# Prompt stick-breaking attention: fp32 suffix sums from four softplus buffers, with the causal mask applied on the Vector engine

A Trainium2 kernel in raw Bass, reviewed for correctness before it was run.

## The reference

~~~python
import jax, jax.numpy as jnp
from jax import lax
import numpy as np
D_MODEL = 1024
BATCH = 1
SEQ = 512
DEPTH = 2
DEC_BATCH = 8
DEC_SEQ = 1
PAST_LEN = 4096
PAGE_SIZE = 128
GLA_HEADS = 4
GLA_DK = 64
GLA_DV = 128
GLA_GATE_RANK = 16
GLA_TAU = 16.0
GLA_CHUNK = 64
SB_HEADS = 8
SB_HEAD_DIM = 64
SB_QBLOCK = 128
SB_BIAS_INIT = -8.0
N_MEM = 256
MEM_HEADS = 4
MEM_HEAD_DIM = 128
D_FF = 2816
FFN_CONV = 3
EPS = 1e-6
GLA_QK = GLA_HEADS * GLA_DK
GLA_VW = GLA_HEADS * GLA_DV
SB_W = SB_HEADS * SB_HEAD_DIM
MEM_WIDTH = MEM_HEADS * MEM_HEAD_DIM
TOKEN_WIDTH = 512
MIX_WIDTH = TOKEN_WIDTH + MEM_WIDTH
GLA_IN = 2 * GLA_QK + 2 * GLA_VW + GLA_GATE_RANK + MEM_WIDTH
SB_IN = 3 * SB_W + MEM_WIDTH
N_GLA_LAYERS = (DEPTH + 1) // 2
N_SB_LAYERS = DEPTH // 2
kernel_name = 'hybrid_gla_stickbreak_memxattn_convffn_step'
def rmsnorm(x, g):
    xf = x.astype(jnp.float32)
    y = xf * lax.rsqrt(jnp.mean(xf * xf, axis=-1, keepdims=True) + EPS)
    return (y * g.astype(jnp.float32)).astype(x.dtype)
def gla_chunked(q, k, v, log_a):
    B, L, H, DK = q.shape
    DV = v.shape[-1]
    C = GLA_CHUNK
    N = L // C
    def blk(t):
        return t.astype(jnp.float32).reshape(B, N, C, H, t.shape[-1]).transpose(1, 0, 3, 2, 4)
    qc, kc, vc, ac = blk(q), blk(k), blk(v), blk(log_a)
    b = jnp.cumsum(ac, axis=3)
    b_last = b[:, :, :, -1, :]
    q_dec = qc * jnp.exp(b)
    k_dec = kc * jnp.exp(-b)
    k_to_end = kc * jnp.exp(b_last[:, :, :, None, :] - b)
    causal = jnp.tril(jnp.ones((C, C), dtype=bool))
    att = jnp.where(causal, jnp.einsum('nbhck,nbhsk->nbhcs', q_dec, k_dec), 0.0)
    o_intra = jnp.einsum('nbhcs,nbhsv->nbhcv', att, vc)
    def step(S, inp):
        qd, kt, vv, bl = inp
        o_inter = jnp.einsum('bhck,bhkv->bhcv', qd, S)
        S = jnp.exp(bl)[..., None] * S + jnp.einsum('bhck,bhcv->bhkv', kt, vv)
        return S, o_inter
    S0 = jnp.zeros((B, H, DK, DV), jnp.float32)
    S_fin, o_inter = lax.scan(step, S0, (q_dec, k_to_end, vc, b_last))
    o = (o_intra + o_inter).transpose(1, 0, 3, 2, 4).reshape(B, L, H, DV)
    return o, S_fin
def gla_recurrent(q, k, v, log_a, S0):
    def step(S, inp):
        qt, kt, vt, at = inp
        S = jnp.exp(at)[..., None] * S + kt[..., :, None] * vt[..., None, :]
        return S, jnp.einsum('bhk,bhkv->bhv', qt, S)
    xs = tuple(t.astype(jnp.float32).transpose(1, 0, 2, 3) for t in (q, k, v, log_a))
    S, o = lax.scan(step, S0.astype(jnp.float32), xs)
    return o.transpose(1, 0, 2, 3), S
def gla_mixer(z, w_gate_up, b_gate, out_norm, S0):
    B, L, _ = z.shape
    o1 = 2 * GLA_QK
    o2 = o1 + GLA_VW
    o3 = o2 + GLA_VW
    o4 = o3 + GLA_GATE_RANK
    q = z[..., :GLA_QK].reshape(B, L, GLA_HEADS, GLA_DK) * (GLA_DK ** -0.5)
    k = z[..., GLA_QK:o1].reshape(B, L, GLA_HEADS, GLA_DK)
    v = z[..., o1:o2].reshape(B, L, GLA_HEADS, GLA_DV)
    g = z[..., o2:o3]
    gd = z[..., o3:o4]
    mq = z[..., o4:]
    log_a = (jax.nn.log_sigmoid((gd @ w_gate_up + b_gate).astype(jnp.float32)) / GLA_TAU).reshape(B, L, GLA_HEADS, GLA_DK)
    if S0 is None:
        o, S = gla_chunked(q, k, v, log_a)
    else:
        o, S = gla_recurrent(q, k, v, log_a, S0)
    o = rmsnorm(o.astype(z.dtype), out_norm).reshape(B, L, GLA_VW)
    return o * jax.nn.silu(g), mq, S
def stick_breaking(q, k, v, bias, q_pos0):
    B, Lq, H, D = q.shape
    Lk = k.shape[1]
    blk = min(SB_QBLOCK, Lq)
    nb = -(-Lq // blk)
    q = jnp.pad(q, ((0, 0), (0, nb * blk - Lq), (0, 0), (0, 0)))
    scale = D ** -0.5
    bias_f = bias.astype(jnp.float32)[None, :, None, None]
    outs = []
    for bi in range(nb):
        i0 = bi * blk
        end = min(Lk, q_pos0 + i0 + blk)
        kb, vb = k[:, :end], v[:, :end]
        z = jnp.einsum('bqhd,bkhd->bhqk', q[:, i0:i0 + blk], kb, preferred_element_type=jnp.float32) * scale + bias_f
        qpos = q_pos0 + i0 + jnp.arange(blk)
        mask = jnp.arange(end)[None, :] < qpos[:, None]
        log_fail = jnp.where(mask, jax.nn.log_sigmoid(-z), 0.0)
        after = lax.cumsum(log_fail, axis=3, reverse=True) - log_fail
        w = jnp.where(mask, jnp.exp(jax.nn.log_sigmoid(z) + after), 0.0)
        outs.append(jnp.einsum('bhqk,bkhd->bqhd', w.astype(v.dtype), vb))
    return jnp.concatenate(outs, axis=1)[:, :Lq]
def sb_mixer(z, bias, past_k, past_v):
    B, L, _ = z.shape
    q = z[..., :SB_W].reshape(B, L, SB_HEADS, SB_HEAD_DIM)
    k = z[..., SB_W:2 * SB_W].reshape(B, L, SB_HEADS, SB_HEAD_DIM)
    v = z[..., 2 * SB_W:3 * SB_W].reshape(B, L, SB_HEADS, SB_HEAD_DIM)
    mq = z[..., 3 * SB_W:]
    if past_k is None:
        o = stick_breaking(q, k, v, bias, 0)
    else:
        keys = jnp.concatenate([past_k.astype(k.dtype), k], axis=1)
        vals = jnp.concatenate([past_v.astype(v.dtype), v], axis=1)
        o = stick_breaking(q, keys, vals, bias, past_k.shape[1])
    return o.reshape(B, L, SB_W), mq, k, v
def mem_kv(mem, g_norm, w_kv, k_norm):
    B, N, _ = mem.shape
    kv = rmsnorm(mem, g_norm) @ w_kv
    mk = rmsnorm(kv[..., :MEM_WIDTH].reshape(B, N, MEM_HEADS, MEM_HEAD_DIM), k_norm)
    mv = kv[..., MEM_WIDTH:].reshape(B, N, MEM_HEADS, MEM_HEAD_DIM)
    return mk, mv
def mem_attend(mq, mk, mv):
    s = jnp.einsum('blhd,bmhd->bhlm', mq, mk.astype(mq.dtype), preferred_element_type=jnp.float32) * (MEM_HEAD_DIM ** -0.5)
    p = jax.nn.softmax(s, axis=-1)
    return jnp.einsum('bhlm,bmhd->blhd', p.astype(mq.dtype), mv.astype(mq.dtype))
def conv_ffn(h, conv_prev, w_up, conv_w, conv_b, w_down):
    L = h.shape[1]
    up = h @ w_up
    gate, val = up[..., :D_FF], up[..., D_FF:]
    ext = jnp.concatenate([conv_prev.astype(gate.dtype), gate], axis=1)
    acc = conv_b
    for t in range(FFN_CONV):
        acc = acc + ext[:, t:t + L] * conv_w[t]
    y = (jax.nn.silu(acc) * val) @ w_down
    return y, ext[:, ext.shape[1] - (FFN_CONV - 1):]
def layer_tail(x, tok, mq, mk, mv, q_norm, w_o, g_ffn, conv_prev, w_up, conv_w, conv_b, w_down):
    B, L, _ = x.shape
    mqn = rmsnorm(mq.reshape(B, L, MEM_HEADS, MEM_HEAD_DIM), q_norm)
    m_out = mem_attend(mqn, mk, mv).reshape(B, L, MEM_WIDTH)
    x = x + jnp.concatenate([tok, m_out], axis=-1) @ w_o
    y, conv_new = conv_ffn(rmsnorm(x, g_ffn), conv_prev, w_up, conv_w, conv_b, w_down)
    return x + y, conv_new
def setup_inputs(seed: int = 0) -> dict:
    key = jax.random.key(seed)
    ks = jax.random.split(key, 32)
    f32 = jnp.float32
    n_pages = PAST_LEN // PAGE_SIZE
    n_phys = (DEC_BATCH * n_pages * 5) // 4
    def nrm(k, shape, scale):
        return jax.random.normal(k, shape, f32) * scale
    def gain(k, shape):
        return 1.0 + 0.02 * jax.random.normal(k, shape, f32)
    page_table = jax.random.permutation(ks[0], n_phys)[:DEC_BATCH * n_pages].reshape(DEC_BATCH, n_pages).astype(jnp.int32)
    return {
        'x_prompt': nrm(ks[1], (BATCH, SEQ, D_MODEL), 1.0),
        'x_sample': nrm(ks[2], (DEC_BATCH, DEC_SEQ, D_MODEL), 1.0),
        'state_gla': nrm(ks[3], (N_GLA_LAYERS, DEC_BATCH, GLA_HEADS, GLA_DK, GLA_DV), 1.0),
        'cache_sb_k': nrm(ks[4], (N_SB_LAYERS, n_phys, PAGE_SIZE, SB_HEADS, SB_HEAD_DIM), 1.0),
        'cache_sb_v': nrm(ks[5], (N_SB_LAYERS, n_phys, PAGE_SIZE, SB_HEADS, SB_HEAD_DIM), 1.0),
        'cache_mem_k': nrm(ks[6], (DEPTH, DEC_BATCH, N_MEM, MEM_HEADS, MEM_HEAD_DIM), 1.0),
        'cache_mem_v': nrm(ks[7], (DEPTH, DEC_BATCH, N_MEM, MEM_HEADS, MEM_HEAD_DIM), 1.0),
        'state_ffn_conv': nrm(ks[8], (DEPTH, DEC_BATCH, FFN_CONV - 1, D_FF), 1.0),
        'page_table': page_table,
        'mem_prompt': nrm(ks[9], (BATCH, N_MEM, D_MODEL), 1.0),
        'norm_mix': gain(ks[10], (DEPTH, D_MODEL)),
        'w_in_gla': nrm(ks[11], (N_GLA_LAYERS, D_MODEL, GLA_IN), D_MODEL ** -0.5),
        'w_gate_up': nrm(ks[12], (N_GLA_LAYERS, GLA_GATE_RANK, GLA_QK), GLA_GATE_RANK ** -0.5),
        'b_gate': nrm(ks[13], (N_GLA_LAYERS, GLA_QK), 0.01),
        'gla_out_norm': gain(ks[14], (N_GLA_LAYERS, GLA_DV)),
        'w_in_sb': nrm(ks[15], (N_SB_LAYERS, D_MODEL, SB_IN), D_MODEL ** -0.5),
        'sb_bias': SB_BIAS_INIT + 0.1 * jax.random.normal(ks[26], (N_SB_LAYERS, SB_HEADS), f32),
        'mem_norm': gain(ks[16], (DEPTH, D_MODEL)),
        'w_mem_kv': nrm(ks[17], (DEPTH, D_MODEL, 2 * MEM_WIDTH), D_MODEL ** -0.5),
        'mem_q_norm': gain(ks[18], (DEPTH, MEM_HEAD_DIM)),
        'mem_k_norm': gain(ks[19], (DEPTH, MEM_HEAD_DIM)),
        'w_out': nrm(ks[20], (DEPTH, MIX_WIDTH, D_MODEL), MIX_WIDTH ** -0.5),
        'norm_ffn': gain(ks[21], (DEPTH, D_MODEL)),
        'w_ffn_up': nrm(ks[22], (DEPTH, D_MODEL, 2 * D_FF), D_MODEL ** -0.5),
        'ffn_conv_w': nrm(ks[23], (DEPTH, FFN_CONV, D_FF), FFN_CONV ** -0.5),
        'ffn_conv_b': nrm(ks[24], (DEPTH, D_FF), 0.01),
        'w_ffn_down': nrm(ks[25], (DEPTH, D_FF, D_MODEL), D_FF ** -0.5),
    }
def reference(x_prompt, x_sample, state_gla, cache_sb_k, cache_sb_v, cache_mem_k, cache_mem_v, state_ffn_conv, page_table, mem_prompt, norm_mix, w_in_gla, w_gate_up, b_gate, gla_out_norm, w_in_sb, sb_bias, mem_norm, w_mem_kv, mem_q_norm, mem_k_norm, w_out, norm_ffn, w_ffn_up, ffn_conv_w, ffn_conv_b, w_ffn_down):
    x = x_prompt
    p_gla, p_sbk, p_sbv, p_mk, p_mv, p_conv = [], [], [], [], [], []
    conv0 = jnp.zeros((x.shape[0], FFN_CONV - 1, D_FF), x.dtype)
    for i in range(DEPTH):
        j = i // 2
        h = rmsnorm(x, norm_mix[i])
        if i % 2 == 0:
            tok, mq, S = gla_mixer(h @ w_in_gla[j], w_gate_up[j], b_gate[j], gla_out_norm[j], None)
            p_gla.append(S.astype(x.dtype))
        else:
            tok, mq, k, v = sb_mixer(h @ w_in_sb[j], sb_bias[j], None, None)
            p_sbk.append(k)
            p_sbv.append(v)
        mk, mv = mem_kv(mem_prompt, mem_norm[i], w_mem_kv[i], mem_k_norm[i])
        p_mk.append(mk)
        p_mv.append(mv)
        x, c = layer_tail(x, tok, mq, mk, mv, mem_q_norm[i], w_out[i], norm_ffn[i], conv0, w_ffn_up[i], ffn_conv_w[i], ffn_conv_b[i], w_ffn_down[i])
        p_conv.append(c)
    y_prompt = x
    x = x_sample
    db = x.shape[0]
    n_pages = page_table.shape[1]
    s_gla, s_sbk, s_sbv, s_conv = [], [], [], []
    for i in range(DEPTH):
        j = i // 2
        h = rmsnorm(x, norm_mix[i])
        if i % 2 == 0:
            tok, mq, S = gla_mixer(h @ w_in_gla[j], w_gate_up[j], b_gate[j], gla_out_norm[j], state_gla[j])
            s_gla.append(S.astype(state_gla.dtype))
        else:
            past_k = cache_sb_k[j][page_table].reshape(db, n_pages * cache_sb_k.shape[2], SB_HEADS, SB_HEAD_DIM)
            past_v = cache_sb_v[j][page_table].reshape(db, n_pages * cache_sb_v.shape[2], SB_HEADS, SB_HEAD_DIM)
            tok, mq, k, v = sb_mixer(h @ w_in_sb[j], sb_bias[j], past_k, past_v)
            s_sbk.append(k)
            s_sbv.append(v)
        x, c = layer_tail(x, tok, mq, cache_mem_k[i], cache_mem_v[i], mem_q_norm[i], w_out[i], norm_ffn[i], state_ffn_conv[i], w_ffn_up[i], ffn_conv_w[i], ffn_conv_b[i], w_ffn_down[i])
        s_conv.append(c)
    y_sample = x
    return (y_prompt, y_sample,
            jnp.stack(p_gla), jnp.stack(s_gla),
            jnp.stack(p_sbk), jnp.stack(p_sbv), jnp.stack(s_sbk), jnp.stack(s_sbv),
            jnp.stack(p_mk), jnp.stack(p_mv),
            jnp.stack(p_conv), jnp.stack(s_conv))
_drawn_inputs = setup_inputs
def setup_inputs(seed=0):
    import zlib
    import numpy as np
    out = dict(_drawn_inputs(seed))
    spreads = {}
    factors = {'cache_sb_k': 4.305,
     'cache_sb_v': 3.463,
     'b_gate': 8.0,
     'gla_out_norm': 5.961,
     'sb_bias': 8.0,
     'mem_norm': 2.89,
     'mem_q_norm': 8.0,
     'mem_k_norm': 2.885,
     'ffn_conv_b': 8.0,
     'norm_ffn': 2.673}
    for name, (base, spread) in spreads.items():
        noise = np.random.default_rng([zlib.crc32(name.encode()), seed]).standard_normal(out[name].shape)
        drawn = base * np.exp(spread * noise) if base else spread * noise
        out[name] = __import__('jax').numpy.asarray(drawn.astype(out[name].dtype))
    for name, factor in factors.items():
        out[name] = (out[name] * factor).astype(out[name].dtype)
    return out
~~~

## The kernel before

This version passed the check below.

Parts that the change does not touch are left out, as marked.

~~~python
import numpy as np
import concourse.bass as bass
from concourse import mybir
from contextlib import ExitStack
F32 = mybir.dt.float32
F32R = mybir.dt.float32r
I32 = mybir.dt.int32
ACT = mybir.ActivationFunctionType
ALU = mybir.AluOpType
AX = mybir.AxisListType
P = 128
D = 1024
KD = D // P
SEQ, NB = 512, 8
TOK = SEQ + NB
HALF = TOK // 2
TT = SEQ // P
GR = 16
CH = 64
NCH = SEQ // CH
GDK, GDV = 64, 128
NMEM, MT = 256, 2
SBH, SBD = 8, 64
PAGES, PAGE = 32, 128
DFF = 2816
NF = DFF // P
PCOL = 256
EPS = 1e-6
KGROUPS = PAGES // 4
MSC = float(P) ** -0.5
MASKED = -float(2 ** 100)
LNEXP = "natural_log_exp_and_others"
PANELS = 50
MEM0, IN0, V0, OUT0 = 0, 4, 10, 12
CHUNKS = ((0, 8, 16), (8, 8, 28), (16, 6, 40))
PIECES = 2 * PANELS
GIN = ((0, 256, 1024, 1280, 1552, 1808), (0, 256, 512, 768, 1536, 1792))
GV = (512, 1024)
S_IN = ((1552, 1808, 0, 256, 512, 768, 1024, 1280), (1536, 1792, 0, 256, 512, 768, 1024, 1280))
S_PANEL_STEP = ([2, 3, 4, 6, 8, 9, 10, 11, 12, 13, 14, 15, 23, 24, 25, 26, 28, 29, 30, 31] + list(range(34, 56)) + list(range(57, 69))
                + [71, 72, 73, 74, 76, 77, 78, 79, 80, 81, 82, 83, 87, 88, 89, 90])
S_STEPS = 92
S_PANELS = len(S_PANEL_STEP)
S_AT = [2, 2] + [2] * 6 + [3] * 12 + [3] * 4 + [2] * 8 + [4, 3, 2, 2, 1]
S_POS = 37
KV_STEPS = 9 * 7 + 23
KV_AT = [1] * 8 + [1, 1, 1, 0] * 3 + [1] * 4 + [1] * 8 + [1, 1, 1, 0] * 4 + [1] * 8 + [1, 1, 1, 0] * 3 + [1] * 8 + [1, 0] * 4 + [1] * 12 + [1] * 4
# ... lines 48 to 88 left out
def build(nc, I, O):
    ctx = ExitStack()
    with ctx:
        def sb(name, shape, dt=F32):
            return ctx.enter_context(nc.sbuf_tensor(name, shape, dt))
        def sem(name):
            return ctx.enter_context(nc.semaphore(name))
# ... lines 96 to 149 left out
        memD = nc.dram_tensor("mem_normed", (P, 2048), F32, kind="Internal").ap()
        PS = ctx.enter_context(nc.psum_tensor("PS", [P, 8, 512], F32))
# ... lines 152 to 162 left out
        NCC = 4 * NF
# ... lines 164 to 202 left out
        S = hlf[:, 4 * TOK:4 * TOK + 2048].rearrange("p (n j v) -> p n j v", n=8, j=2)
        SS = scr[:, 2080:4128].rearrange("p (b j v) -> p b j v", b=8, j=2)
        kdiag = scr[0:NB, 0:2048].rearrange("p (b n) -> p b n", b=8)
        kS = flat2(actS[0:NB, :, :])[:, 0:512]
        sq_s, sq8, r_s, o_s, lb_s, la_s, e_s, gd_s = (ss[:, 0:64], ss[:, 64:72], ss[:, 72:104], ss[:, 104:136], ss[:, 136:152],
                                                      ss[:, 152:168], ss[:, 168:184], ss[0:GR, 184:192])
        om2 = prod[:, 0:2, :]
        om = flat2(rowsS[:, :, :])
        xmix = ss[:, 0:64]
        ktok = hlf[:, 4 * TOK:4 * TOK + 2048].rearrange("p (t n) -> p t n", t=4)
        SBO = {0: 0, 1: 512, 3: 896, 2: 1024}
        SBW = 1280
        sbz = [scr[:, SBW * p:SBW * p + SBW] for p in range(4)]
        sbt = [ringF[:, SBW * p:SBW * p + SBW] for p in range(2)]
        sb_hi, sb_lo = ([ringR[:, SBW * (a + p):SBW * (a + p) + SBW] for p in range(2)] for a in (2, 4))
        identR, onesR, triR, laterR = (ringR[:, 6 * SBW + P * k:6 * SBW + P * k + P] for k in range(4))
        sb_even = hhf[:, 4 * TOK:4 * TOK + SBW]
        def sbw(h):
            return sbz[h % 4] if h % 2 else sb_even
        def s5(k):
            return scr[:, 3400 + 256 * k:3656 + 256 * k]
        zs, zb, lg, cs = (s5(k).rearrange("p (h g) -> p h g", h=SBH) for k in range(4))
        sp_s = s5(4).rearrange("p (h g) -> p h g", h=SBH)
        wsb = s5(5).rearrange("p (g c) -> p g c", c=32)
        pb = [scr[:, 1024 * p:1024 * p + 1024].rearrange("p (t m) -> p t m", t=4) for p in range(2)]
        pT = [scr[:, 2048 + 1024 * p:3072 + 1024 * p].rearrange("p (m n) -> p m n", m=2) for p in range(2)]
        ext = [scr[:, 522 * p:522 * p + 522] for p in range(2)]
        acc = [scr[:, 1044 + 520 * p:1564 + 520 * p] for p in range(2)]
# ... lines 231 to 243 left out
        k_in = [sem("k_in0"), sem("k_in1")]
        v_in = [sem("v_in0"), sem("v_in1")]
        dense_free = [sem(f"dense_free{n}") for n in range(4)]
        x_in, mem_in, row_in, bc_in, xs_in, gd_in, pt_in, ss_in = (sem(n) for n in ("x_in", "mem_in", "row_in", "bc_in", "xs_in", "gd_in", "pt_in", "ss_in"))
        k_used, v_used, const_ok, half_done, piece_done, whi_ok, wlo_ok, act_step = (sem(n) for n in ("k_used", "v_used", "const_ok", "half_done", "piece_done", "whi_ok", "wlo_ok", "act_step"))
        dve_step, pool_step, sq_ok, sq_used, rstd_ok, htmp_ok, hhi_ok, hl_ok = (sem(n) for n in ("dve_step", "pool_step", "sq_ok", "sq_used", "rstd_ok", "htmp_ok", "hhi_ok", "hl_ok"))
        memr_ok, memh_ok, memhi_ok, memlo_ok, memd_st, memd_in, kss_ok, kr_ok = (sem(n) for n in ("memr_ok", "memh_ok", "memhi_ok", "memlo_ok", "memd_st", "memd_in", "kss_ok", "kr_ok"))
        mk_ok, mem_st, wg_hi_ok, wg_ok, mq_ok, ln_ok, eb_ok, ked_ok = (sem(n) for n in ("mk_ok", "mem_st", "wg_hi_ok", "wg_ok", "mq_ok", "ln_ok", "eb_ok", "ked_ok"))
        kee_ok, ke_ok, qk_ok, att_done, att_out, att_ok, keT_ok, kv_done = (sem(n) for n in ("kee_ok", "ke_ok", "qk_ok", "att_done", "att_out", "att_ok", "keT_ok", "kv_done"))
        st_ok, o_done, o_out, eg_ok, mixf_ok, mixhi_ok, sc_done, mx_ok = (sem(n) for n in ("st_ok", "o_done", "o_out", "eg_ok", "mixf_ok", "mixhi_ok", "sc_done", "mx_ok"))
        pe_ok, pn_ok, sbc_ok, po_done, pohi_ok, po_out, ga_ok, gc_ok = (sem(n) for n in ("pe_ok", "pn_ok", "sbc_ok", "po_done", "pohi_ok", "po_out", "ga_ok", "gc_ok"))
        ge_ok, acthi_ok, act_ok, tail_st, z_done, z_read, zl_ok, spr_ok = (sem(n) for n in ("ge_ok", "acthi_ok", "act_ok", "tail_st", "z_done", "z_read", "zl_ok", "spr_ok"))
        sphi_ok, r_done, zr_ok, splo_ok, w_ok, sbo_done, sbhi_ok, kt_st = (sem(n) for n in ("sphi_ok", "r_done", "zr_ok", "splo_ok", "w_ok", "sbo_done", "sbhi_ok", "kt_st"))
        y_st, state_st, s_rcopy, s_sum_done, s_ev, s_sq, s_r, s_h = (sem(n) for n in ("y_st", "state_st", "s_rcopy", "s_sum_done", "s_ev", "s_sq", "s_r", "s_h"))
        s_ln, s_la, s_e, s_kd, s_sc, s_smx_ok, s_sme, s_smn = (sem(n) for n in ("s_ln", "s_la", "s_e", "s_kd", "s_sc", "s_smx_ok", "s_sme", "s_smn"))
        s_SS, s_o_even, s_g, s_mix, s_acc, s_silu, s_act, s_st = (sem(n) for n in ("s_SS", "s_o_even", "s_g", "s_mix", "s_acc", "s_silu", "s_act", "s_st"))
        qcol_ok, bz_ok, bl_ok, bcs_ok, bzr_ok, bw_ok, bom_ok, bf_done = (sem(n) for n in ("qcol_ok", "bz_ok", "bl_ok", "bcs_ok", "bzr_ok", "bw_ok", "bom_ok", "bf_done"))
        br_done, bq_done, xhi_ok, xlo_ok = (sem(n) for n in ("br_done", "bq_done", "xhi_ok", "xlo_ok"))
        B4, B5, B6 = (Bank(b, sem(f"full{b}"), sem(f"free{b}")) for b in (4, 5, 6))
        def rows_bank(n):
            return 4 if n % 2 else 5
        def sums_bank(n):
            return 6 if n % 2 else 7
        def results_read(eng, n):
            eng.wait_ge(s_ev, (n + 1) // 2)
            if n >= 2:
                B6.read(eng, ("sum", n - 1 if n % 2 == 0 else n - 2))
        FULL, PROMPT = (0, TOK), (0, SEQ)
        HL_BASE = (0, 8, 12, 20, 28, 32)
# ... lines 273 to 305 left out
        UPS = [j for f0, nf, j0 in CHUNKS for j in range(j0, j0 + nf)]
# ... lines 307 to 317 left out
        def _(pe):
# ... lines 319 to 384 left out
            def slot(r):
                pe.wait_ge(s_in[r % 4], 16 * (r // 4 + 1))
                return sring[r % 4]
            def rows(r, src, n, k0=0, nk=None, first=True, last_=True):
                nk = nk or src.shape[1]
                if first and n % 2:
# ... lines 391 to 398 left out
                last.then_inc(s_free[r % 4], 1)
            def sums(n, by_token=False):
                if n % 2:
                    B4.read(pe, ("row", n))
# ... lines 403 to 408 left out
                if by_token:
                    mm(PS[0:NB, b, 0:PCOL], selb[:, :], rowsS[:, n % 2, :], start=True, stop=True).then_inc(s_sum_done, 1)
                    return
                for c in range(2):
# ... lines 413 to 689 left out
            def in_projection(l):
                B = (B4, B6) if l == 0 else (B5, B5)
# ... lines 692 to 709 left out
                def between():
                    i = cursor.pos % 4
                    if l == 0 and i < 2:
                        B4.put(pe, ("gate", i))
                        mm(PS[:, 4, :], wgu[:, P * i:P * i + P], gdT, start=True, stop=True).then_inc(B4.full, 1)
                    norm_sums(("mq", l, cursor.pos % 4 if l == 0 else (cursor.pos - S_POS - 96) % 4), [B5] if l else [B6], 1, cuts(PROMPT))
                    after_piece()
# ... lines 717 to 826 left out
            def sb_prompt():
                pe.wait_ge(k_used, 64)
                pe.wait_ge(bom_ok, NB)
                for b in range(4):
                    pe.wait_ge(dense_free[b], pl.dense[b])
                def key_rows(t):
                    tr_unit((B5, B6)[t % 2], ("ktok", t), [(P * j, zT[:, 4 + j, P * t:P * t + P]) for j in range(4)])
                def scores(h):
                    j, r = h // 2, 64 * (h % 2)
                    if h:
                        pe.wait_ge(z_read, h)
                    for kc in range(TT):
                        w = SEQ - P * kc
                        mm(PSf[:, SBO[kc]:SBO[kc] + w], zT[r:r + 64, 4 + j, P * kc:P * kc + P],
                           zT[r:r + 64, j, P * kc:SEQ], start=True, stop=False)
                        last = mm(PSf[:, SBO[kc]:SBO[kc] + P], identR, laterR, start=False, stop=True)
                    last.then_inc(z_done, 1)
                def suffix_sums(h):
                    pe.wait_ge(splo_ok, h + 1)
                    if h:
                        pe.wait_ge(zr_ok, h)
                    parts_ = (sb_hi[h % 2], sb_lo[h % 2])
                    for kc in range(TT):
                        w = SEQ - P * kc
                        o = 2048 + SBO[kc]
                        for x in parts_:
                            last = mm(PSf[:, o:o + w], triR, x[:, SBO[kc]:SBO[kc] + w], start=(x is parts_[0]),
                                      stop=(kc == TT - 1 and x is parts_[1]))
                        for k2 in range(kc + 1, TT):
                            w2 = SEQ - P * k2
                            for x in parts_:
                                last = mm(PSf[:, o + P * (k2 - kc):o + P * (k2 - kc) + w2], onesR,
                                          x[:, SBO[k2]:SBO[k2] + w2], start=False, stop=(k2 == TT - 1 and x is parts_[1]))
                    last.then_inc(r_done, 1)
                def values(p):
                    pe.wait_ge(w_ok, 2 * p + 2)
                    if p:
                        pe.wait_ge(hl_ok, HL_BASE[4] + p)
                    for kc in range(TT):
                        w = SEQ - P * kc
                        for h in (2 * p, 2 * p + 1):
                            r = 64 * (h % 2)
                            last = mm(PS[r:r + 64, 3, P * kc:SEQ], vT[:, kc, SBD * h:SBD * h + SBD],
                                      sbw(h)[:, SBO[kc]:SBO[kc] + w], start=(kc == 0), stop=(kc == TT - 1))
                    last.then_inc(sbo_done, 1)
                pe.wait_ge(sbc_ok, 1)
                scores(0)
                key_rows(0)
                key_rows(1)
                scores(1)
                key_rows(2)
                key_rows(3)
                scores(2)
                pe.wait_ge(B5.free, B5.n)
                pe.wait_ge(B6.free, B6.n)
                for h in range(SBH):
                    suffix_sums(h)
                    if h + 3 < SBH:
# ... lines 885 to 889 left out
            def mem_scores(h):
                if h == 0:
                    pe.wait_ge(z_read, SBH)
                elif h == 1:
                    pe.wait_ge(hl_ok, HL_BASE[4] + 4)
# ... lines 895 to 901 left out
            def mem_prompt_sb():
                mem_scores(1)
                pe.wait_ge(zr_ok, SBH)
                for a in range(4):
                    pe.wait_ge(pn_ok, 4 + a + 1)
# ... lines 907 to 958 left out
        def _(sp):
# ... lines 960 to 1011 left out
            def sample_panel(r):
# ... lines 1013 to 1017 left out
                dst = flat2(sring[s]).rearrange("p (k n) -> p k n", n=n)[:, 0:src.shape[1], :]
                sp.dma_start(dst, src).then_inc(s_in[s], 16)
            def pages(cache, ring, arrived, n):
                b, g = n // KGROUPS, n % KGROUPS
# ... lines 1022 to 1056 left out
            for r in range(2, 4):
                sample_panel(r)
            sp.dma_start(knorm[:, :, :], I["mem_k_norm"].rearrange("(a l) d -> a l d", a=1).to_broadcast((P, 2, P))).then_inc(bc_in, 16)
            sp.dma_start(sbb[:, :], I["sb_bias"].to_broadcast((P, SBH))).then_inc(bc_in, 16)
            sp.dma_start(pt[:, :], I["page_table"].rearrange("(a b) n -> a (b n)", a=1)).then_inc(pt_in, 16)
            g, r, kn, vn = 2, 4, 0, 0
# ... lines 1063 to 1111 left out
        def _(pool):
            steps = Steps(pool, pool_step)
            gp = nc.gpsimd
            gp.memset(ident[:, :], 0.0).then_inc(pool_step, 1)
            gp.memset(ones[:, :], 1.0).then_inc(pool_step, 1)
            gp.memset(tri[:, :], 1.0).then_inc(pool_step, 1)
            gp.memset(keepp[:, :, :], 1.0).then_inc(pool_step, 1)
            gp.memset(eps[:, :], EPS).then_inc(pool_step, 1)
            gp.memset(sel[:, :], 0.0).then_inc(pool_step, 1)
            gp.memset(selb[:, :], 0.0).then_inc(pool_step, 1)
            gp.memset(selm[:, :, :, :], 0.0).then_inc(pool_step, 1)
            gp.memset(hS[:, :, :], 0.0).then_inc(pool_step, 1)
            gp.memset(mixS[:, :, :], 0.0).then_inc(pool_step, 1)
            gp.memset(later[:, :], 0.0).then_inc(pool_step, 1)
            steps.n = 11
            pool.wait_ge(pool_step, 11)
            af = gp.affine_select
            steps.link(af(out=ident[:, :], in_=ident[:, :], compare_op=ALU.not_equal, fill=1.0, base=0, pattern=[[-1, P]], channel_multiplier=1))
            gp.memset(st[:, 100:101], 0.0).then_inc(const_ok, 1)
            steps.link(af(out=tri[:, :], in_=tri[:, :], compare_op=ALU.is_ge, fill=0.0, base=0, pattern=[[-1, P]], channel_multiplier=1))
            steps.link(af(out=later[:, :], in_=later[:, :], compare_op=ALU.is_gt, fill=MASKED, base=0, pattern=[[1, P]], channel_multiplier=-1))
# ... lines 1133 to 1139 left out
            steps.link(af(out=selm[:, :, :, :], in_=selm[:, :, :, :], compare_op=ALU.not_equal, fill=1.0, base=0,
                          pattern=[[-1, 4], [-16, 2], [-36, 4]], channel_multiplier=1))
            gp.memset(st[:, 101:102], 0.0).then_inc(const_ok, 1)
            pool.wait_ge(memr_ok, 1)
            pool.dma_start(memD, flat2(memR)).then_inc(memd_st, 16)
            def low_part(g, h):
                n = 4 * g + h
                src, w = half_src(g // PANELS, g % PANELS, h)
                pool.wait_ge(whi_ok, n + 1)
                gp.tensor_tensor(part_as(n, 1, src, w), src, part_as(n, 0, src, w), ALU.subtract).then_inc(wlo_ok, 1)
            def gla_masks():
                for h in range(4):
                    pool.wait_ge(att_out, h + 1)
                    steps.link(af(out=att[:, h], in_=att[:, h], compare_op=ALU.is_ge, fill=0.0, base=0,
                                  pattern=[[0, TT], [1, P]], channel_multiplier=-1))
                    a = att[:, h].rearrange("p t (c n) -> p t c n", c=2)
                    af(out=a, in_=a, compare_op=ALU.is_ge, fill=0.0, base=0, pattern=[[0, TT], [-CH, 2], [0, CH]],
                       channel_multiplier=1).then_inc(att_ok, 1)
            def sb_lows():
                flat = lambda ap: ap.rearrange("t h d -> t (h d)")
                B5.read(pool, ("ktok", 2))
                B6.read(pool, ("ktok", 3))
                pool.dma_start(flat(O["sb_kp"][0, 0]).rearrange("(t p) n -> p t n", p=P), ktok).then_inc(kt_st, 16)
                pool.dma_start(flat(O["sb_vp"][0, 0]).rearrange("(t p) n -> p t n", p=P), vT).then_inc(kt_st, 16)
                for h in range(SBH):
                    pool.wait_ge(sphi_ok, h + 1)
                    gp.tensor_tensor(sb_lo[h % 2], sbt[h % 2], sb_hi[h % 2], ALU.subtract).then_inc(splo_ok, 1)
            for g in range(2 * PANELS):
                l, j = g // PANELS, g % PANELS
                for h in range(4):
                    low_part(g, h)
                    if j == OUT0 and h == 1:
                        if l == 0:
                            gla_masks()
                        else:
                            sb_lows()
                if j == 6:
                    pool.wait_ge(mk_ok, l + 1)
                    for b in (2, 3):
                        pool.wait_ge(dense_free[b], dense_uses(l, "mem", b))
                    pool.dma_start(O["mem_k"][l, 0].rearrange("(t p) h d -> p t (h d)", p=P), memK).then_inc(mem_st, 16)
                    pool.dma_start(O["mem_v"][l, 0].rearrange("(t p) h d -> p t (h d)", p=P), memV).then_inc(mem_st, 16)
                if j == 48:
                    B5.read(pool, ("tail", l, 5))
                    for rows, c, n in ((memB[0:2 + NB, :], 0, 2048), (tail_row(l, 4), 2048, 512), (tail_row(l, 5), 2560, 256)):
                        pool.dma_start(O["conv_p"][l, 0, :, c:c + n], rows[0:2, :]).then_inc(tail_st, 16)
                        pool.dma_start(O["conv_s"][l, :, 1, c:c + n], rows[2:2 + NB, :]).then_inc(tail_st, 16)
                    pool.dma_start(O["conv_s"][l, :, 0, :], I["state_ffn_conv"][l, :, 1, :]).then_inc(tail_st, 16)
# ... lines 1188 to 1194 left out
            pool.wait_ge(mem_st, 64)
            pool.wait_ge(kt_st, 32)
            pool.wait_ge(tail_st, 224)
            pool.wait_ge(y_st, 80)
            pool.wait_ge(memd_st, 16)
        RSTD_USERS = ([(memr_ok, 1), (hl_ok, 8)] + [(mq_ok, h + 1) for h in range(4)] + [(hl_ok, HL_BASE[1] + h + 1) for h in range(4)]
                      + [(hl_ok, HL_BASE[2] + 8), (hl_ok, HL_BASE[3] + 8)] + [(mq_ok, 4 + h + 1) for h in range(4)])
        LAST_PANEL = {}
# ... lines 1203 to 1205 left out
        def _(act):
# ... lines 1207 to 1212 left out
            def tables(name):
                if name == LNEXP and pl.table != name:
                    nc.scalar.preload_act_table_set(LNEXP)
                pl.table = name
            def copy(dst, src):
                return fn(dst, src, ACT.Copy)
            def split(n):
# ... lines 1220 to 1257 left out
            def memory_high(a):
                act.wait_ge(memh_ok, 2)
                copy(mem_hi1[a], memH[:, 4 * a:4 * a + 4, :]).then_inc(memhi_ok, 1)
            def abs_exp_ln(dst, src, done):
                tables(LNEXP)
                steps.link(fn(dst, src, ACT.Abs))
                steps.link(fn(dst, dst, ACT.Exp, scale=-1.0))
                fn(dst, dst, ACT.Ln, bias=one).then_inc(done, 1)
            def samples():
                def rcopy(n):
# ... lines 1268 to 1425 left out
            def mix_in(l):
                base = 2 * PANELS * l
                for i in range(24):
# ... lines 1429 to 1462 left out
                    if 8 <= i < 20:
# ... lines 1464 to 1466 left out
                        piece_out(base + i)
                        copy(zT[:, m, 0:SEQ], PS[:, m % 4, :]).then_inc(dense_free[m % 4], 1)
                    if i == 13:
                        B = B5 if l else B4
# ... lines 1471 to 1483 left out
            def gla():
                for h in range(4):
                    act.wait_ge(att_done, h + 1)
                    copy(att[:, h], PS[:, h, :].rearrange("p (t n) -> p t n", t=TT)).then_inc(att_out, 1)
                at(24)
                B4.get(act, ("keT", 0))
                copy(keT[:, 0], PS[:, 4, :].rearrange("p (t n) -> p t n", t=TT)).then_inc(B4.free, 1)
                at(25)
                for b in range(4):
                    act.wait_ge(dense_free[b], dense_uses(0, "in", 4 + b))
                fn(zT[:, 4:8, 0:SEQ], zT[:, 4:8, 0:SEQ], ACT.Silu).then_inc(eg_ok, 1)
                tables("silu")
                at(26)
# ... lines 1497 to 1587 left out
                        if c == 2 and l == 0 and k == 1:
                            memory_high(0)
                        if c == 2 and l == 0:
                            x_square(0, "ffn", i, k, cols)
                            if k == KD - 1:
                                rstd_of(("mix", 1), D, [B5], cuts(PROMPT))
                        if l == 0:
                            at(S_POS + 8 + i)
                        i += 1
            def sb_constants():
                act.wait_ge(k_used, 64)
                act.wait_ge(v_used, 64)
                for dst, src in ((identR, ident), (laterR, later), (triR, tri), (onesR, ones)):
                    last = copy(dst, src[:, :])
                last.then_inc(sbc_ok, 1)
            def mem_exp(h):
                act.wait_ge(sbo_done, 3)
                act.wait_ge(mx_ok, 4 + h + 1)
                tables(LNEXP)
                for t in range(TT):
                    last = fn(pb[h % 2][:, t, :], PS[:, 2 * (h % 2) + t // 2, 256 * (t % 2):256 * (t % 2) + 256], ACT.Exp,
                              scale=MSC, bias=s_mx(h % 2)[:, t:t + 1], accum_out=s_sum(h % 2)[:, t:t + 1])
                last.then_inc(pe_ok, 1)
            def sb_prompt():
                def softplus(h):
                    act.wait_ge(z_read, h + 1)
                    if h >= 2:
                        act.wait_ge(splo_ok, h - 1)
                    abs_exp_ln(sbt[h % 2], sbz[h % 4], zl_ok)
                def high(h):
                    act.wait_ge(spr_ok, h + 1)
                    if h >= 2:
                        act.wait_ge(r_done, h - 1)
                    copy(sb_hi[h % 2], sbt[h % 2]).then_inc(sphi_ok, 1)
                def key_rows(t):
                    B5.get(act, ("ktok", t))
                    copy(ktok[:, t, :], PS[:, 5, :]).then_inc(B5.free, 1)
                def outputs(p):
                    act.wait_ge(sbo_done, p + 1)
                    copy(hh[:, p, 0:SEQ], PS[:, 3, :]).then_inc(sbhi_ok, 1)
                softplus(0)
                key_rows(0)
                high(0)
                key_rows(2)
                softplus(1)
                for h in range(SBH):
                    if h + 1 < SBH:
                        high(h + 1)
                    if h and h % 2 == 0:
                        outputs(h // 2 - 1)
                    if h + 2 < SBH:
                        softplus(h + 2)
                    act.wait_ge(zr_ok, h + 1)
                    if h >= 2 and h % 2 == 0:
                        act.wait_ge(sbo_done, h // 2)
                    fn(sbw(h), sbz[h % 4], ACT.Exp).then_inc(w_ok, 1)
                mem_exp(0)
                outputs(3)
            def mem_prompt_sb():
                mem_exp(1)
# ... lines 1648 to 1706 left out
        def _(dve):
# ... lines 1708 to 1713 left out
            def norm_split(stage, s, gains, cols, ks=range(KD)):
# ... lines 1715 to 1719 left out
                def whole(k):
                    stt(htmp[k % 4][:, 0:w], xT[:, k, 0:w], gains(k), r, ALU.mult, ALU.mult).then_inc(htmp_ok, 1)
                if 0 in ks:
                    for k in range(4):
                        whole(k)
                for k in ks:
                    dve.wait_ge(hhi_ok, KD * stage + k + 1)
                    tt(hl[:, k, 0:w], htmp[k % 4][:, 0:w], hh[:, k, 0:w], ALU.subtract).then_inc(hl_ok, 1)
                    if k + 4 < KD:
                        dve.wait_ge(hl_ok, HL_BASE[s] + k + 1)
# ... lines 1730 to 1740 left out
            def sample_squares():
                link(tt(small(sq_s), xS, xS, ALU.mult))
                v.tensor_reduce(sq8, sq_s.rearrange("p (k b) -> p b k", b=NB), AX.X, ALU.add).then_inc(s_sq, 1)
            def sample_norm(n, c):
                dve.wait_ge(s_r, n)
# ... lines 1746 to 1748 left out
            def samples():
                def ev(n, dst, src=None):
                    dve.wait_ge(s_sum_done, n + 1)
                    if len(dst.shape) == 2:
                        copy(dst, PS[0:NB, sums_bank(n), 0:PCOL]).then_inc(B6.free if n % 2 else s_ev, 1)
                    else:
                        copy(dst, small(PS[:, sums_bank(n), 0:2 * NB])).then_inc(B6.free if n % 2 else s_ev, 1)
                def ev_add(n, m):
                    dve.wait_ge(s_sum_done, n + 1)
                    x = xT[:, 2 * m:2 * m + 2, SEQ:TOK]
                    tt(x, x, small(PS[:, sums_bank(n), 0:2 * NB]), ALU.add).then_inc(B6.free if n % 2 else s_ev, 1)
                def ev_up(u):
                    j = u // 2
# ... lines 1762 to 1765 left out
                def query_norm(n, l):
                    dve.wait_ge(s_r, n)
                    stt(zS[:, 8:12, :], zS[:, 8:12, :], c_qn(l), small(r_s), ALU.mult, ALU.mult).then_inc(s_h, 1)
                def scores(l, g):
                    r = (5, 59)[l] + 2 * g
                    s = r % 4
                    for b in (2 * g, 2 * g + 1):
# ... lines 1773 to 1779 left out
                        pr = prod[:, 2 * (b % 2):2 * (b % 2) + 2, :]
                        tt(pr, sring[s][:, 2 * (b % 2):2 * (b % 2) + 2, :], PS[:, 6:7, :].to_broadcast((P, 2, 512)), ALU.mult).then_inc(B6.free, 1)
                        B6.read(dve, ("qb", l, b))
                        last = v.tensor_reduce(sm[:, :, b, :], pr.rearrange("p m (h d) -> p m h d", h=4), AX.X, ALU.add)
# ... lines 1784 to 2031 left out
            def mix_in(l):
                base = 2 * PANELS * l
                kk = memK.rearrange("p t (h d) -> p (t h) d", d=P)
                for i in range(24):
# ... lines 2036 to 2050 left out
                    if i == 13:
                        B = B5 if l else B6
# ... lines 2053 to 2078 left out
            def gla():
                at(24)
                B6.get(dve, ("keT", 1))
                copy(keT[:, 1], PS[:, 6, :].rearrange("p (t n) -> p t n", t=TT)).then_inc(B6.free, 1)
                at(25)
                dve.wait_ge(kv_done, 1)
# ... lines 2085 to 2096 left out
            def mem_prompt(l):
                def token_low(h):
                    dve.wait_ge(mixhi_ok, h + 1)
                    tt(hl[:, h, 0:SEQ], raw_o[:, h], hh[:, h, 0:SEQ], ALU.subtract).then_inc(hl_ok, 1)
                for h in range(4 + 1):
                    if h < 4:
# ... lines 2103 to 2106 left out
                        if l == 0:
# ... lines 2108 to 2112 left out
                            link(stt(o, o, c_on, gla_rstd[h], ALU.mult, ALU.mult))
                            tt(o, o, zT[:, 4 + h, 0:SEQ], ALU.mult).then_inc(mixf_ok, 1)
                            if h:
                                token_low(h - 1)
                    elif l == 0:
                        token_low(3)
                    if h >= 1:
# ... lines 2120 to 2128 left out
                        if l == 0 and a == 0:
                            dve.wait_ge(state_st, 64)
                        tt(hl[:, 4 + a, 0:SEQ], PS[:, 2 * (a % 2), :], hh[:, 4 + a, 0:SEQ], ALU.subtract).then_inc(po_out, 1)
                    if l == 0:
                        at(32 + h)
            def add_piece(l, stage, gi, i, k, cols):
                piece_out(gi)
                b = dense_bank(i, cols)
                x = shaped(xT[:, k, 0:cols[1]], cols)
                tt(x, x, dense_view(i, cols), ALU.add).then_inc(dense_free[b], 1)
            def out_projection(l, cols):
                base = 2 * PANELS * l + 24
# ... lines 2141 to 2149 left out
            def ffn(l, cols):
                i, base, w = 0, 2 * PANELS * l + 32, cols[1]
                def act_low_of(f, f0):
                    dve.wait_ge(acthi_ok, NF * l + f + 1)
                    tt(act_lo[:, f - f0, 0:w], sg[f % 2][:, 0:w], act_hi[:, f - f0, 0:w], ALU.subtract).then_inc(act_ok, 1)
                dve.wait_ge(hl_ok, HL_BASE[3 * l + 2] + KD)
                for p in range(2):
                    link(v.memset(ext[p][:, 0:2], 0.0))
                for c, (f0, nf, j0) in enumerate(CHUNKS):
                    for f in range(f0, f0 + nf):
# ... lines 2160 to 2167 left out
                        copy(tails[:, f, 0:n], ext[p][:, SEQ:SEQ + n])
                        stt(a[:, 0:SEQ], ext[p][:, 0:SEQ], c_conv(l, 0, f), a[:, 0:SEQ], ALU.mult, ALU.add).then_inc(gc_ok, 1)
                        if f > f0:
                            act_low_of(f - 1, f0)
# ... lines 2172 to 2199 left out
            def memory_parts():
# ... lines 2201 to 2203 left out
                dve.wait_ge(memhi_ok, 1)
                tt(mem_lo, memH, mem_hi, ALU.subtract).then_inc(memlo_ok, 1)
                dve.wait_ge(memlo_ok, 1)
            def memory_low(a):
                dve.wait_ge(memhi_ok, a + 2)
                tt(mem_lo1[a], memH[:, 4 * a:4 * a + 4, :], mem_hi1[a], ALU.subtract).then_inc(memlo_ok, 1)
                dve.wait_ge(memlo_ok, a + 2)
            def mem_max(h):
# ... lines 2212 to 2220 left out
                last.then_inc(pn_ok, 1)
            def sb_prompt():
                def key_rows(t):
                    B6.get(dve, ("ktok", t))
                    copy(ktok[:, t, :], PS[:, 6, :]).then_inc(B6.free, 1)
                def evict(h):
                    dve.wait_ge(z_done, h + 1)
                    if h >= 4 and h % 2:
                        dve.wait_ge(sbo_done, (h - 4) // 2 + 1)
                    elif h >= 4:
                        dve.wait_ge(w_ok, h - 3)
                    ts(sbz[h % 4], PSf[:, 0:SBW], SBD ** -0.5, sbb[:, h:h + 1], ALU.mult, ALU.add).then_inc(z_read, 1)
                def softplus(h):
                    dve.wait_ge(z_read, h + 1)
                    dve.wait_ge(zl_ok, h + 1)
                    stt(sbt[h % 2], sbz[h % 4], 0.0, sbt[h % 2], ALU.max, ALU.add).then_inc(spr_ok, 1)
                def token_low(j):
                    dve.wait_ge(sbhi_ok, j + 1)
                    tt(hl[:, j, 0:SEQ], PS[:, 3, :], hh[:, j, 0:SEQ], ALU.subtract).then_inc(hl_ok, 1)
                evict(0)
                key_rows(1)
                evict(1)
                softplus(0)
                key_rows(3)
                evict(2)
                softplus(1)
                for h in range(SBH):
                    dve.wait_ge(r_done, h + 1)
                    tt(sbz[h % 4], sbz[h % 4], PSf[:, 2048:2048 + SBW], ALU.subtract).then_inc(zr_ok, 1)
                    if h + 3 < SBH:
                        evict(h + 3)
# ... lines 2252 to 2257 left out
            def mem_prompt_sb():
                mem_normalise(0)
                mem_max(1)
                dve.wait_ge(kt_st, 32)
                for a in range(4):
                    B6.get(dve, ("pT", 1, a, 1))
                    copy(pT[a % 2][:, 1, :], PS[:, 6, :]).then_inc(B6.free, 1)
                    if a == 0:
                        dve.wait_ge(xhi_ok, 1)
                        heads = PS[:, 7, 0:64].rearrange("p (j b c) -> p j b c", j=4, c=2)
                        for c in range(2):
                            tt(hl[64 * c:64 * c + 64, 0:4, SEQ:TOK], heads[64 * c:64 * c + 64, :, :, c],
                               hh[64 * c:64 * c + 64, 0:4, SEQ:TOK], ALU.subtract)
                        tt(hl[:, 4:8, SEQ:TOK], mixS[:, 4:8, 0:NB], hh[:, 4:8, SEQ:TOK], ALU.subtract).then_inc(xlo_ok, 1)
                    if a + 1 < 4:
                        mem_normalise(a + 1)
                    if a + 2 < 4:
                        mem_max(a + 2)
                    dve.wait_ge(pohi_ok, 4 + a + 1)
                    tt(hl[:, 4 + a, 0:SEQ], PS[:, 5, :], hh[:, 4 + a, 0:SEQ], ALU.subtract).then_inc(po_out, 1)
            dve.wait_ge(const_ok, 2)
            B6.get(dve, "xs")
# ... lines 2280 to 2288 left out
            pl.norm += 1
            tt(memR, memR, rstd[:, 0:1, 0:NMEM].to_broadcast((P, KD, NMEM)), ALU.mult).then_inc(memr_ok, 1)
            for k in range(1, KD, 2):
                B6.get(dve, ("x", k))
# ... lines 2293 to 2296 left out
            dve.wait_ge(wg_hi_ok, 1)
            tt(wgp[:, 1], wgd[:, :, :], wgp[:, 0], ALU.subtract).then_inc(wg_ok, 1)
            sample_taps(0)
            mix_in(0)
# ... lines 2301 to 2319 left out
INS = ["x_prompt", "x_sample", "state_gla", "cache_sb_k", "cache_sb_v", "cache_mem_k", "cache_mem_v", "state_ffn_conv",
# ... lines 2321 to 2323 left out
OUTS = [("y_p", (1, 512, 1024)), ("y_s", (8, 1, 1024)), ("gla_p", (1, 1, 4, 64, 128)), ("gla_s", (1, 8, 4, 64, 128)),
        ("sb_kp", (1, 1, 512, 8, 64)), ("sb_vp", (1, 1, 512, 8, 64)), ("sb_ks", (1, 8, 1, 8, 64)), ("sb_vs", (1, 8, 1, 8, 64)),
        ("mem_k", (2, 1, 256, 4, 128)), ("mem_v", (2, 1, 256, 4, 128)), ("conv_p", (2, 1, 2, 2816)), ("conv_s", (2, 8, 2, 2816))]
def kernel(**inputs):
# ... lines 2328 to 2331 left out
    for name in INS:
        a = np.ascontiguousarray(inputs[name])
        arrays[name] = a
        I[name] = nc.dram_tensor(name, a.shape, mybir.dt.from_np(a.dtype), kind="ExternalInput").ap()
    for name, shape in OUTS:
        O[name] = nc.dram_tensor(name, shape, F32, kind="ExternalOutput").ap()
# ... lines 2338 to 2341 left out
~~~

## The change

The prompt stick-breaking stage drops its float32r high/low split. The suffix-sum matmuls now read the fp32 softplus tile directly with the fp32 `tri` and `ones`, which removes the Scalar engine's high copies, GpSimd's low subtractions and the rounded copies of `tri` and `ones`. The diagonal mask is no longer an identity matmul into the scores; the Vector engine adds `later` to the four diagonal blocks after eviction and signals `sbc_ok`. The freed ring space holds four softplus buffers instead of two, so the Scalar engine can run further ahead.

~~~diff
--- before.py
+++ after.py
@@ -212,11 +212,9 @@
         ktok = hlf[:, 4 * TOK:4 * TOK + 2048].rearrange("p (t n) -> p t n", t=4)
         SBO = {0: 0, 1: 512, 3: 896, 2: 1024}
         SBW = 1280
         sbz = [scr[:, SBW * p:SBW * p + SBW] for p in range(4)]
-        sbt = [ringF[:, SBW * p:SBW * p + SBW] for p in range(2)]
-        sb_hi, sb_lo = ([ringR[:, SBW * (a + p):SBW * (a + p) + SBW] for p in range(2)] for a in (2, 4))
-        identR, onesR, triR, laterR = (ringR[:, 6 * SBW + P * k:6 * SBW + P * k + P] for k in range(4))
+        sbt = [ringF[:, SBW * p:SBW * p + SBW] for p in range(4)]
         sb_even = hhf[:, 4 * TOK:4 * TOK + SBW]
         def sbw(h):
             return sbz[h % 4] if h % 2 else sb_even
         def s5(k):
@@ -252,9 +250,9 @@
         kee_ok, ke_ok, qk_ok, att_done, att_out, att_ok, keT_ok, kv_done = (sem(n) for n in ("kee_ok", "ke_ok", "qk_ok", "att_done", "att_out", "att_ok", "keT_ok", "kv_done"))
         st_ok, o_done, o_out, eg_ok, mixf_ok, mixhi_ok, sc_done, mx_ok = (sem(n) for n in ("st_ok", "o_done", "o_out", "eg_ok", "mixf_ok", "mixhi_ok", "sc_done", "mx_ok"))
         pe_ok, pn_ok, sbc_ok, po_done, pohi_ok, po_out, ga_ok, gc_ok = (sem(n) for n in ("pe_ok", "pn_ok", "sbc_ok", "po_done", "pohi_ok", "po_out", "ga_ok", "gc_ok"))
         ge_ok, acthi_ok, act_ok, tail_st, z_done, z_read, zl_ok, spr_ok = (sem(n) for n in ("ge_ok", "acthi_ok", "act_ok", "tail_st", "z_done", "z_read", "zl_ok", "spr_ok"))
-        sphi_ok, r_done, zr_ok, splo_ok, w_ok, sbo_done, sbhi_ok, kt_st = (sem(n) for n in ("sphi_ok", "r_done", "zr_ok", "splo_ok", "w_ok", "sbo_done", "sbhi_ok", "kt_st"))
+        r_done, zr_ok, w_ok, sbo_done, sbhi_ok, kt_st = (sem(n) for n in ("r_done", "zr_ok", "w_ok", "sbo_done", "sbhi_ok", "kt_st"))
         y_st, state_st, s_rcopy, s_sum_done, s_ev, s_sq, s_r, s_h = (sem(n) for n in ("y_st", "state_st", "s_rcopy", "s_sum_done", "s_ev", "s_sq", "s_r", "s_h"))
         s_ln, s_la, s_e, s_kd, s_sc, s_smx_ok, s_sme, s_smn = (sem(n) for n in ("s_ln", "s_la", "s_e", "s_kd", "s_sc", "s_smx_ok", "s_sme", "s_smn"))
         s_SS, s_o_even, s_g, s_mix, s_acc, s_silu, s_act, s_st = (sem(n) for n in ("s_SS", "s_o_even", "s_g", "s_mix", "s_acc", "s_silu", "s_act", "s_st"))
         qcol_ok, bz_ok, bl_ok, bcs_ok, bzr_ok, bw_ok, bom_ok, bf_done = (sem(n) for n in ("qcol_ok", "bz_ok", "bl_ok", "bcs_ok", "bzr_ok", "bw_ok", "bom_ok", "bf_done"))
@@ -836,28 +834,24 @@
                     if h:
                         pe.wait_ge(z_read, h)
                     for kc in range(TT):
                         w = SEQ - P * kc
-                        mm(PSf[:, SBO[kc]:SBO[kc] + w], zT[r:r + 64, 4 + j, P * kc:P * kc + P],
-                           zT[r:r + 64, j, P * kc:SEQ], start=True, stop=False)
-                        last = mm(PSf[:, SBO[kc]:SBO[kc] + P], identR, laterR, start=False, stop=True)
+                        last = mm(PSf[:, SBO[kc]:SBO[kc] + w], zT[r:r + 64, 4 + j, P * kc:P * kc + P],
+                                  zT[r:r + 64, j, P * kc:SEQ], start=True, stop=True)
                     last.then_inc(z_done, 1)
                 def suffix_sums(h):
-                    pe.wait_ge(splo_ok, h + 1)
+                    x = sbt[h % 4]
+                    pe.wait_ge(spr_ok, h + 1)
                     if h:
                         pe.wait_ge(zr_ok, h)
-                    parts_ = (sb_hi[h % 2], sb_lo[h % 2])
                     for kc in range(TT):
                         w = SEQ - P * kc
                         o = 2048 + SBO[kc]
-                        for x in parts_:
-                            last = mm(PSf[:, o:o + w], triR, x[:, SBO[kc]:SBO[kc] + w], start=(x is parts_[0]),
-                                      stop=(kc == TT - 1 and x is parts_[1]))
+                        last = mm(PSf[:, o:o + w], tri[:, :], x[:, SBO[kc]:SBO[kc] + w], start=True, stop=(kc == TT - 1))
                         for k2 in range(kc + 1, TT):
                             w2 = SEQ - P * k2
-                            for x in parts_:
-                                last = mm(PSf[:, o + P * (k2 - kc):o + P * (k2 - kc) + w2], onesR,
-                                          x[:, SBO[k2]:SBO[k2] + w2], start=False, stop=(k2 == TT - 1 and x is parts_[1]))
+                            last = mm(PSf[:, o + P * (k2 - kc):o + P * (k2 - kc) + w2], ones[:, :],
+                                      x[:, SBO[k2]:SBO[k2] + w2], start=False, stop=(k2 == TT - 1))
                     last.then_inc(r_done, 1)
                 def values(p):
                     pe.wait_ge(w_ok, 2 * p + 2)
                     if p:
@@ -868,9 +862,8 @@
                             r = 64 * (h % 2)
                             last = mm(PS[r:r + 64, 3, P * kc:SEQ], vT[:, kc, SBD * h:SBD * h + SBD],
                                       sbw(h)[:, SBO[kc]:SBO[kc] + w], start=(kc == 0), stop=(kc == TT - 1))
                     last.then_inc(sbo_done, 1)
-                pe.wait_ge(sbc_ok, 1)
                 scores(0)
                 key_rows(0)
                 key_rows(1)
                 scores(1)
@@ -1154,26 +1147,23 @@
                                   pattern=[[0, TT], [1, P]], channel_multiplier=-1))
                     a = att[:, h].rearrange("p t (c n) -> p t c n", c=2)
                     af(out=a, in_=a, compare_op=ALU.is_ge, fill=0.0, base=0, pattern=[[0, TT], [-CH, 2], [0, CH]],
                        channel_multiplier=1).then_inc(att_ok, 1)
-            def sb_lows():
+            def sb_stores():
                 flat = lambda ap: ap.rearrange("t h d -> t (h d)")
                 B5.read(pool, ("ktok", 2))
                 B6.read(pool, ("ktok", 3))
                 pool.dma_start(flat(O["sb_kp"][0, 0]).rearrange("(t p) n -> p t n", p=P), ktok).then_inc(kt_st, 16)
                 pool.dma_start(flat(O["sb_vp"][0, 0]).rearrange("(t p) n -> p t n", p=P), vT).then_inc(kt_st, 16)
-                for h in range(SBH):
-                    pool.wait_ge(sphi_ok, h + 1)
-                    gp.tensor_tensor(sb_lo[h % 2], sbt[h % 2], sb_hi[h % 2], ALU.subtract).then_inc(splo_ok, 1)
             for g in range(2 * PANELS):
                 l, j = g // PANELS, g % PANELS
                 for h in range(4):
                     low_part(g, h)
                     if j == OUT0 and h == 1:
                         if l == 0:
                             gla_masks()
                         else:
-                            sb_lows()
+                            sb_stores()
                 if j == 6:
                     pool.wait_ge(mk_ok, l + 1)
                     for b in (2, 3):
                         pool.wait_ge(dense_free[b], dense_uses(l, "mem", b))
@@ -1596,11 +1586,8 @@
                         i += 1
             def sb_constants():
                 act.wait_ge(k_used, 64)
                 act.wait_ge(v_used, 64)
-                for dst, src in ((identR, ident), (laterR, later), (triR, tri), (onesR, ones)):
-                    last = copy(dst, src[:, :])
-                last.then_inc(sbc_ok, 1)
             def mem_exp(h):
                 act.wait_ge(sbo_done, 3)
                 act.wait_ge(mx_ok, 4 + h + 1)
                 tables(LNEXP)
@@ -1609,31 +1596,23 @@
                               scale=MSC, bias=s_mx(h % 2)[:, t:t + 1], accum_out=s_sum(h % 2)[:, t:t + 1])
                 last.then_inc(pe_ok, 1)
             def sb_prompt():
                 def softplus(h):
-                    act.wait_ge(z_read, h + 1)
-                    if h >= 2:
-                        act.wait_ge(splo_ok, h - 1)
-                    abs_exp_ln(sbt[h % 2], sbz[h % 4], zl_ok)
-                def high(h):
-                    act.wait_ge(spr_ok, h + 1)
-                    if h >= 2:
-                        act.wait_ge(r_done, h - 1)
-                    copy(sb_hi[h % 2], sbt[h % 2]).then_inc(sphi_ok, 1)
+                    act.wait_ge(sbc_ok, h + 1)
+                    if h >= 4:
+                        act.wait_ge(r_done, h - 3)
+                    abs_exp_ln(sbt[h % 4], sbz[h % 4], zl_ok)
                 def key_rows(t):
                     B5.get(act, ("ktok", t))
                     copy(ktok[:, t, :], PS[:, 5, :]).then_inc(B5.free, 1)
                 def outputs(p):
                     act.wait_ge(sbo_done, p + 1)
                     copy(hh[:, p, 0:SEQ], PS[:, 3, :]).then_inc(sbhi_ok, 1)
                 softplus(0)
                 key_rows(0)
-                high(0)
                 key_rows(2)
                 softplus(1)
                 for h in range(SBH):
-                    if h + 1 < SBH:
-                        high(h + 1)
                     if h and h % 2 == 0:
                         outputs(h // 2 - 1)
                     if h + 2 < SBH:
                         softplus(h + 2)
@@ -2229,12 +2208,17 @@
                         dve.wait_ge(sbo_done, (h - 4) // 2 + 1)
                     elif h >= 4:
                         dve.wait_ge(w_ok, h - 3)
                     ts(sbz[h % 4], PSf[:, 0:SBW], SBD ** -0.5, sbb[:, h:h + 1], ALU.mult, ALU.add).then_inc(z_read, 1)
+                    dve.wait_ge(z_read, h + 1)
+                    for o, n in ((0, 512), (896, 128)):
+                        blocks = sbz[h % 4][:, o:o + 2 * n].rearrange("p (a n) -> p a n", a=2)[:, :, 0:P]
+                        last = tt(blocks, blocks, later[:, :].rearrange("p (a n) -> p a n", a=1).to_broadcast((P, 2, P)), ALU.add)
+                    last.then_inc(sbc_ok, 1)
                 def softplus(h):
-                    dve.wait_ge(z_read, h + 1)
+                    dve.wait_ge(sbc_ok, h + 1)
                     dve.wait_ge(zl_ok, h + 1)
-                    stt(sbt[h % 2], sbz[h % 4], 0.0, sbt[h % 2], ALU.max, ALU.add).then_inc(spr_ok, 1)
+                    stt(sbt[h % 4], sbz[h % 4], 0.0, sbt[h % 4], ALU.max, ALU.add).then_inc(spr_ok, 1)
                 def token_low(j):
                     dve.wait_ge(sbhi_ok, j + 1)
                     tt(hl[:, j, 0:SEQ], PS[:, 3, :], hh[:, j, 0:SEQ], ALU.subtract).then_inc(hl_ok, 1)
                 evict(0)
~~~

## The check

The check is the build for the chip, then a run in the instruction-level simulator with its race detector on. The run must end, and the outputs must be finite and agree with the reference within bounds. The ways it can end:

A. it passes
B. a data race: two accesses to the same memory (SBUF, PSUM or DRAM) that nothing orders, a PSUM bank conflict among them
C. a semaphore race: a wait that different increments can meet, or an increment or clear that is not ordered with a wait and can change what the wait sees
D. deadlock or hang: instructions wait on each other for ever, whether the build finds the cycle, the simulator stops, or the run times out
E. NaN or inf turns up in an output or on the way
F. wrong values: finite, but they differ from the reference by more than the check allows
G. a read of memory that was never written or still holds another tile's data, or an access out of bounds
H. the build refuses the kernel: no space, an operand or instruction that the hardware rules do not allow, or a check of the builder such as low-precision accumulation
I. the chip stops the program with an error

## The review, before the run

**Softplus buffers `sbt`.** There are now four, at ring columns 0 to 5120.
- The Scalar engine writes `sbt[h % 4]`, the Vector engine finishes it (`spr_ok`), and TensorE reads it after `pe.wait_ge(spr_ok, h + 1)`.
- Reuse is guarded by `if h >= 4: act.wait_ge(r_done, h - 3)`. `suffix_sums(h-4)` is the increment that brings `r_done` to h-3, so the count is exact. It also covers the older Vector write, because TensorE had already waited on `spr_ok`.
- The first write over the page ring is still behind `k_used` 64 and `v_used` 64 in `sb_constants`. That function must precede `sb_prompt` on the Scalar engine, or the old version would have hung.
- The old `ringR` slices already ran to column 8192, so 5120 fits if `ringF` views the same storage. That definition is not shown.

**Meaning of `sbc_ok`.**
- The Scalar engine's increment is gone. The Vector engine makes one per `evict(h)`, eight in all.
- Both waits use h+1, and there is a single producer.
- Only the second mask add carries the increment. The first precedes it in order on the same queue, a pattern the passing code uses for `xlo_ok`.

**Scores `sbz`.**
- `ts` writes, `dve.wait_ge(z_read, h + 1)` closes the same-engine read-after-write, and then the mask adds run.
- Abs waits on `sbc_ok`. The in-place suffix subtraction follows the Vector `softplus(h)`, which waited on both `sbc_ok` and `zl_ok`.
- The reuse guards in `evict` (`w_ok`, `sbo_done`) are unchanged.
- TensorE may overwrite score banks after `z_read`, while masking continues in SBUF only.

**Removed `pe.wait_ge(sbc_ok, 1)`.** This deserves the least trust, because it also ordered `scores(0)`, and through `z_done` the first `sbz` writes, after the Scalar engine's earlier work.
- What remains on TensorE is `k_used` 64, `bom_ok` NB and every `dense_free`.
- `dense_free` covers `zT` and banks 0 to 3.
- `bom_ok` NB should lie downstream of every sample use of `scr` (zs through `wsb`).
- Key transposes go through B5 and B6.
- Bank 4 is first written in `suffix_sums(0)`. That waits on `spr_ok`, then `zl_ok`, so it comes after `sb_constants` on the Scalar engine.

**Mask geometry.**
- The diagonal blocks start at 0, 512, 896 and 1024. The pair (0, 512) gives 0 and 512; (896, 128) gives 896 and 1024. Each is 128 wide and disjoint.
- `later` is 0 where the query index exceeds the key index and -2^100 elsewhere.
- The Vector engine waited on `const_ok` 2, which follows the linked write of `later`.

**Numerics.** A masked z becomes -2^100. Abs gives 2^100, Exp of its negative gives 0, Ln(0+1) gives 0 and max gives 0, so softplus is 0. The final Exp also gives 0. Skipping the 1/8 scale on the mask is harmless. Unmasked entries gain exactly 0, and fp32 sums need no low part.

**PSUM groups.**
- Scores are now single matmuls with start and stop.
- Bank 1 and bank 5 each hold kc=1 and kc=3. The kc=3 start comes after kc=1 is complete. The Trainium skill's "PSUM — Partial Sum Buffer" says such a start clears written-bits and not data, so the kc=1 values survive.
- Suffix groups keep the same order: tri with start, ones accumulating, stop at k2=3.

**Deadlock.**
- `scores(1)` needs `z_read` 1, which needs only `scores(0)`.
- Scalar `softplus(h+2)` needs `sbc_ok` h+3 from an earlier Vector trip, and at most `r_done` h-1.
- Every remaining wait points backwards. GpSimd merely leaves this stage earlier, and its later `low_part` calls still wait on `whi_ok`.

**Build rules.**
- Plain fp32 matmuls already occur in the scores and values.
- `tri` and `ones` are 128 wide, since the old copies matched 128-column targets.
- The broadcast of `later` has the form already used on `PS[:, 6:7, :]`.
- No removed name appears in the shown remainder.

Chances: A 86%, B 5%, C 1%, D 3%, E 1%, F 2%, G 1%, H 1%, I 0%.

Forecast: A

## The result

The version passed the check. It also gave the right result on a Trainium2 chip.

## Why

The version passed the check and gave the right result on a chip. No run with a part left out is printed, so the reasons below come from the code, and every "would have" is not run.

**Softplus buffers.** The Scalar engine writes `sbt[h % 4]`, the Vector engine finishes it with `spr_ok`, and TensorE reads it after `pe.wait_ge(spr_ok, h + 1)`. Reuse is held by `if h >= 4: act.wait_ge(r_done, h - 3)`. For h = 4 that is `r_done` at 1, which `suffix_sums(0)`, the last reader of buffer 0, provides. The same order also follows from another wait: `sbc_ok` at 5 comes from `evict(4)`, which stands in the Vector engine's trip 1, after its wait for `r_done` at 2. A guard of `h - 4`, met at 0, would have been too weak taken alone, but it would not have opened a race here.

**The mask after eviction.** `ts` writes `sbz` and the mask adds read it on the same engine. The added `dve.wait_ge(z_read, h + 1)` orders the two. The Trainium skill, "VectorE: DVE Perf Modes", states that program order and the pipeline drain do not make such a read safe. Without that wait the mask could have been added to stale bytes.

Abs used to wait on `z_read`. It now waits on `sbc_ok`, raised by the second mask add. Left on `z_read`, it could have read scores without their mask.

**One producer for `sbc_ok`.** The Scalar engine's `last.then_inc(sbc_ok, 1)` is gone, so only `evict` raises the count, once per head. Had the old increment stayed, `sbc_ok` at h + 1 could have been met after only h masks.

**Mask geometry.** `SBO` puts the diagonal blocks at 0, 512, 896 and 1024. The pair (0, 512) gives 0 and 512, and (896, 128) gives 896 and 1024. Key block 3 lies before key block 2 in the tile. A mask laid out in key order would have covered the wrong columns.

**Numerics.** `later` holds 0 or -2^100. A masked entry becomes about -2^100, so its softplus is 0 and its final Exp is 0. Unmasked diagonal entries gain exactly 0. The mask no longer passes through the factor 1/8, which changes nothing. Dropping the high and low parts is sound because the matmuls now read the fp32 tile itself.

**Shared PSUM banks.** Key blocks 1 and 3 share a bank in the scores and again in the suffix sums. In both loops block 1 has received its last matmul before block 3 issues `start=True`, so clearing written-bits leaves no unfinished group behind. Interleaving the two in the suffix sums, where block 1 accumulates, could have turned an addition into an overwrite.

**Direct reads of `tri` and `ones`.** In this stage TensorE formerly read rounded copies. It now reads GpSimd's own tiles. `dve.wait_ge(const_ok, 2)` comes early in the Vector program and `spr_ok` comes later from the same engine, so TensorE's wait on `spr_ok` carries that order.

**No cycle.** In loop trip h the Scalar engine calls `softplus(h + 2)`, which needs `sbc_ok` at h + 3. The matching `evict(h + 2)` stands in the Vector engine's trip h - 1, or before its loop when h is 0. The other wait there needs at most `r_done` at h - 1.

**Not settled.** `pe.wait_ge(sbc_ok, 1)` was removed at the head of the stage. In the passing run the race detector reported no order missing. Which of `k_used`, `bom_ok` and `dense_free` does the work is not isolated by any run, and the producer of `bom_ok` is not in the printed lines.

## On a chip

The skill page "PSUM — Partial Sum Buffer" says that two engines in one bank and quadrant at the same time raise an error on trn2, and that colliding reads mostly return wrong data. Here a chip run also gave the right result, but it exercised only the timing it met.

## The review in hindsight

The forecast of A was right. It traced the reuse guard with numbers: "`suffix_sums(h-4)` is the increment that brings `r_done` to h-3, so the count is exact." That is right, though the review did not note that the wait on `sbc_ok` already implies this count. With the single producer of `sbc_ok` and the block offsets 0, 512, 896 and 1024, it covered the main things that the change altered.

There is one real gap. The review checks `const_ok` only for the Vector engine's read of `later`. It treats `tri` and `ones` as a question of width, yet TensorE now reads those GpSimd tiles directly instead of the Scalar engine's copies. The order does hold, through the Vector engine's early `dve.wait_ge(const_ok, 2)` and the later `spr_ok`, and that chain deserved a line.

The place named as least trustworthy, the removed TensorE wait, was a fair choice. Its closing rested partly on "should lie downstream" for `bom_ok`, which the printed code does not prove.

## What to carry to other kernels

When a semaphore keeps its name but changes its producer, list every old increment and every old wait, and check that none is left and that no removed wait carried an order for something else. When a buffer ring grows, work the reuse count out for the first reused slot: with four buffers, the write for head 4 must come after the reader of head 0, through that wait or through another. When a matmul switches from copies to the original tiles, trace which wait now orders the engine that wrote the originals. When a step splits into two instructions on one engine and the second reads what the first wrote, look for a wait or an explicit drain between them, and see that consumers of the finished tile wait on the second.
